# A change to a kernel

A Trainium2 kernel in Tile. Each change is traced through the code before it is run; then its result is given, and at the end why.

## The inputs

From the reference program:

~~~python
D_MODEL = 2048
BATCH = 1
SEQ = 256
DEPTH = 1
HEAD_DIM = 128
N_HEADS = D_MODEL // HEAD_DIM
N_HEADS_SB = N_HEADS // 2
N_HEADS_DIL = N_HEADS - N_HEADS_SB
D_SB = N_HEADS_SB * HEAD_DIM
D_DIL = N_HEADS_DIL * HEAD_DIM
QKV_WIDTH = 3 * (D_SB + D_DIL)
DILATED_BRANCHES = ((128, 1), (512, 4), (2048, 16))
QUERY_BLOCK = 128
D_FF = 5504
CONV_WIDTH = 3
ROPE_THETA = 10000.0
RMS_EPS = 1e-6
kernel_name = 'hybrid_stickbreaking_dilated_convffn_layer'
_drawn_inputs = setup_inputs
def setup_inputs(seed: int = 0) -> dict:
    key = jax.random.key(seed)
    ks = jax.random.split(key, 16)
    f32 = jnp.float32
    def gain(k, n):
        return 1.0 + 0.05 * jax.random.normal(k, (DEPTH, n), f32)
    return {
        'x': jax.random.normal(ks[0], (BATCH, SEQ, D_MODEL), f32),
        'pre_mix_gain': gain(ks[1], D_MODEL),
        'post_mix_gain': gain(ks[2], D_MODEL),
        'pre_ffn_gain': gain(ks[3], D_MODEL),
        'post_ffn_gain': gain(ks[4], D_MODEL),
        'w_in': jax.random.normal(ks[5], (DEPTH, D_MODEL, QKV_WIDTH), f32) * D_MODEL ** -0.5,
        'sb_out_gain': gain(ks[6], D_SB),
        'dil_out_gain': gain(ks[7], D_DIL),
        'w_out': jax.random.normal(ks[8], (DEPTH, D_SB + D_DIL, D_MODEL), f32) * (D_SB + D_DIL) ** -0.5,
        'w_up': jax.random.normal(ks[9], (DEPTH, D_MODEL, 2 * D_FF), f32) * D_MODEL ** -0.5,
        'conv_w': jax.random.normal(ks[10], (DEPTH, CONV_WIDTH, 2 * D_FF), f32) * CONV_WIDTH ** -0.5,
        'conv_b': 0.02 * jax.random.normal(ks[11], (DEPTH, 2 * D_FF), f32),
        'w_down': jax.random.normal(ks[12], (DEPTH, D_FF, D_MODEL), f32) * D_FF ** -0.5,
    }
def setup_inputs(seed=0):
    import zlib
    import numpy as np
    out = dict(_drawn_inputs(seed))
    spreads = {}
    factors = {'conv_b': 3.435}
    for name, (base, spread) in spreads.items():
        noise = np.random.default_rng([zlib.crc32(name.encode()), seed]).standard_normal(out[name].shape)
        drawn = base * np.exp(spread * noise) if base else spread * noise
        out[name] = __import__('jax').numpy.asarray(drawn.astype(out[name].dtype))
    for name, factor in factors.items():
        out[name] = (out[name] * factor).astype(out[name].dtype)
    return out
~~~

## The kernel

This version passes the check below. Parts that the changes do not touch are left out, as marked.

~~~python
from contextlib import ExitStack
import numpy as np
import concourse.bass as bass
import concourse.tile as tile
from concourse import mybir
from concourse._compat import with_exitstack
F32 = mybir.dt.float32
F32R = mybir.dt.float32r
BF16 = mybir.dt.bfloat16
AF = mybir.ActivationFunctionType
ALU = mybir.AluOpType
PSUM = bass.MemoryType.PSUM
P = 128
D = 2048
S = 256
KT = D // P
NH = 16
DFF = 5504
FT = DFF // P
EPS = 1e-6
RAW_BUFS = 5
SCALE = 128.0 ** -0.5
NEG = -1e30
C_TRI, C_LNC, C_COS, C_SIN, C_MSK, C_ID, C_END = 0, 128, 512, 768, 1024, 1280, 1408
P_PRE, P_HEAD, P_FFN, P_CW, P_CB, P_END = 0, 16, 32, 48, 48 + 258, 48 + 258 + 86
OPENING = (((0,), (0, 0)), ((1,), (0, 1)), ((1, 0), (1, 1)), ((2,), (3,), (0, 2)), ((0, 3), (1, 2)), ((1, 3),))
NPAIR = 17
LATE_PAIRS = 2
HELD = 4
SINGLE_BEHIND = (0, 2, 4, 5, 7, 9, 11, 12, 14)
def _tiles_of_ff():
    pairs, singles, k = [], [], 0
    for m in range(NPAIR):
        pairs.append((k, k + 1))
        k += 2
        if m in SINGLE_BEHIND:
            singles.append(k)
            k += 1
    assert k == FT
    return pairs, singles
PAIRS, SINGLES = _tiles_of_ff()
PLACE = {k: (m, odd) for m, pr in enumerate(PAIRS) for odd, k in enumerate(pr)}
T24_MADE = ((4, 9, 13, 14, 15, 16), (2, 5, 8, 11, 14))
T24_KEPT = [(cp, j) for cp in range(2) for j in range(NPAIR) if j not in T24_MADE[cp]]
def _down_plan(cp):
    left = list(SINGLES)
    before, behind = ((2, (13, 14, 15)), (1, (0, 2, 6, 10)))[cp]
    plan = [("one", left.pop(0)) for _ in range(before)]
    for m in range(NPAIR):
        plan.append(("pair", m))
        if m in behind:
            plan.append(("one", left.pop(0)))
    assert len(left) == HELD
    return plan + [("one", k) for k in left]
class Halves:
    def __init__(self, tiles, part=None):
        self.tiles, self.part = tiles, part
    def __getitem__(self, at):
        rows, k, *rest = at
        t = self.tiles[k // (KT // 2)]
        at = (rows, k % (KT // 2)) + (() if self.part is None else (self.part,)) + tuple(rest)
        return t[at]
class Columns:
    def __init__(self):
        self.halves = []
    def __getitem__(self, at):
        rows, t, cs = at
        h = cs.start // 1024
        assert (cs.stop - 1) // 1024 == h
        return self.halves[h][rows, t, cs.start - 1024 * h:cs.stop - 1024 * h]
@with_exitstack
def layer_kernel(ctx: ExitStack, tc: tile.TileContext, a, out: bass.AP):
    nc = tc.nc
    V, A, T, G = nc.vector, nc.scalar, nc.tensor, nc.gpsimd
    cpool = ctx.enter_context(tc.tile_pool(name="cpool", bufs=1))
    wpool = ctx.enter_context(tc.tile_pool(name="wpool", bufs=3))
    small = ctx.enter_context(tc.tile_pool(name="small", bufs=4))
    ps_mm = ctx.enter_context(tc.tile_pool(name="ps_mm", bufs=4, space=PSUM))
    ps_at = ctx.enter_context(tc.tile_pool(name="ps_at", bufs=4, space=PSUM))
    pinned = [False]
    def pin(ins):
        if pinned[0]:
            tc.keep_in_program_order(ins)
        return ins
    HALF = 1024
    LOW_AT = 80
    def load(src, w, piece=HALF):
        raws = []
        for lo in range(0, w, piece):
            n = min(piece, w - lo)
            raw = wpool.tile([P, n], F32, tag="raw", name="raw", bufs=RAW_BUFS, padded_shape=[P, HALF])
            nc.sync.dma_start(raw, src[:, lo:lo + n])
            raws.append(raw)
        return raws
    def split(raws, kind):
        return [low(raw, high(raw, kind), kind) for raw in raws]
    def high(raw, kind=None):
        at = LOW_AT if kind == "up" else 0
        wh = wpool.tile([P, at + raw.shape[1]], F32R, tag="wh", name="wh", bufs=4, padded_shape=[P, HALF + P])[:, at:]
        pin(A.copy(wh, raw))
        return wh
    def low(raw, wh, kind=None):
        at = LOW_AT if kind in ("qk", "up") else 0
        wl = wpool.tile([P, at + raw.shape[1]], F32R, tag="wl", name="wl", bufs=4, padded_shape=[P, HALF + P])[:, at:]
        pin(V.tensor_tensor(wl, raw, wh.bitcast(F32), op=ALU.subtract))
        return wh, wl
    def mm_stationary(ps, parts, h, low_first):
        lows, highs = ([(low, k) for k in range(KT)] for low in (1, 0))
        order = lows + highs if low_first else highs[:-1] + lows[:1] + highs[-1:] + lows[1:]
        for i, (low, k) in enumerate(order):
            w = parts[k // 8][low][:, k % 8 * P:(k % 8 + 1) * P]
            edge = dict(start=(i == 0), stop=(i == 2 * KT - 1), skip_group_check=True)
            if low:
                T.matmul(ps[:, 0, :], w, h[:, k, 0, :], **edge)
            else:
                T.matmul(ps, w, h[:, k, :, :], **edge)
    def mm_folded(ps, parts, h, low_first, between=None, wide=()):
# ... lines 118 to 120 left out
        for i, (low, k, part) in enumerate(order):
            w = parts[k // 8][low][:, k % 8 * P:(k % 8 + 1) * P]
            pinned[0] = between is not None
            pin(T.matmul(ps, w, h[:, k, part, :], start=(i == 0), stop=(i == 3 * KT - 1)))
            if between and i == 41:
                between()
            pinned[0] = False
            if i in wide:
                T.matmul(spare, w, h[:, k, :, :], start=True, stop=True)
    def mm_stationary_late(two, h):
        def mm(c, k, low, part, **kw):
            ps, parts = two[c]
            T.matmul(ps, parts[k // 8][low][:, k % 8 * P:(k % 8 + 1) * P], h[:, k, part, :], skip_group_check=True, **kw)
# ... lines 134 to 139 left out
        for half in range(2):
            for c in range(2):
                for k in range(half * KT // 2, (half + 1) * KT // 2):
                    mm(c, k, 0, 1, start=False, stop=(c == 0 and k == KT - 1))
        for k in range(KT // 2, KT):
            mm(1, k, 1, 0, start=False, stop=(k == KT - 1))
    def mm_moving(ps, parts, hi, lo, k0, first, last, ts=(0, 1)):
        k1 = k0
        for i, (wh, wl) in enumerate(parts):
            n = wh.shape[1] // 512
            for t in ts:
                tc_ = slice(t * P, (t + 1) * P)
                for j in range(n):
                    k = k1 + j
                    ws = wh[:, j * 512:(j + 1) * 512]
                    T.matmul(ps[t], hi[:, k, tc_], ws, start=(first and i == 0 and j == 0), stop=False)
                    T.matmul(ps[t], lo[:, k, tc_], ws, start=False, stop=False)
                for j in range(n):
                    k = k1 + j
                    T.matmul(ps[t], hi[:, k, tc_], wl[:, j * 512:(j + 1) * 512], start=False,
                             stop=(last and i == len(parts) - 1 and j == n - 1))
            k1 += n
    def rstd_of(v, n):
        l = apool.tile([P, n], F32, tag=f"rl{n}", name="rl", bufs=4)
        A.activation(l, v, AF.Ln)
        r0 = apool.tile([P, n], F32, tag=f"r0{n}", name="r0", bufs=4)
        A.activation(r0, l, AF.Exp, scale=-0.5)
        q = apool.tile([P, n], F32, tag=f"rq{n}", name="rq", bufs=4)
        V.tensor_tensor(q, r0, r0, op=ALU.mult)
        V.tensor_tensor(q, q, v, op=ALU.mult)
        V.tensor_scalar(q, q, -0.5, 1.5, op0=ALU.mult, op1=ALU.add)
        r = apool.tile([P, n], F32, tag=f"rr{n}", name="rr", bufs=4)
        V.tensor_tensor(r, r0, q, op=ALU.mult)
        return r
# ... lines 174 to 185 left out
    for j in range(FT):
        for s in range(2):
            chunks.append(("up", j, s, a["w_up"][j, s], 2048))
    raws, parts_of, between = {}, {}, {}
    LOADS, SPLITS = 2, 1
    def ahead(i, splits=SPLITS):
        if i + LOADS >= len(chunks):
            down.load(2 * (i + 1 + LOADS - len(chunks)))
        if i + 1 == len(chunks):
            down.prepare(2)
        while len(raws) < min(len(chunks), i + 1 + LOADS):
            j = len(raws)
            if j in between:
                nc.sync.dma_start(*between[j])
            raws[j] = load(chunks[j][3], chunks[j][4])
        while len(parts_of) < min(len(chunks), i + 1 + splits):
            j = len(parts_of)
            parts_of[j] = split(raws[j], chunks[j][0])
        return parts_of[i]
    A.preload_act_table_set("natural_log_exp_and_others")
    hT2 = Halves([cpool.tile([P, KT // 2, 2, S], F32R, tag=f"hT{i}", name=f"hT{i}") for i in range(2)])
    ident = cpool.tile([P, P], F32, name="ident")
    negones = cpool.tile([P, P], F32, name="negones")
    par = cpool.tile([P, P_END], F32, name="par")
    hT = [Halves(hT2.tiles, i) for i in range(2)]
    phA = tc.tile_pool(name="phA", bufs=2)
    apool = phA.__enter__()
    cst = apool.tile([P, C_END - P], F32, name="cst", bufs=1)
    gpre = small.tile([P, KT], F32, name="gpre", bufs=1, padded_shape=[P, KT + 32])
    x1 = apool.tile([P, 2, D], F32, name="x1", bufs=1)
    x1_kept = nc.dram_tensor("x1_kept", (S, D), F32, kind="Internal").ap()
    mix = [apool.tile([P, NH, S], F32R, name=f"mix{i}", bufs=1) for i in range(2)]
    mg = apool.tile([P, 2, D], F32, name="mg", bufs=1)
    gbc = apool.tile([P, D], F32, name="gbc", bufs=1)
    xt = mg.rearrange("p t d -> p (t d)").rearrange("p (k s) -> p k s", k=KT)
    def load_x(lo, hi, eng=nc.sync):
        eng.dma_start(xt[:, lo:hi, :], a["xT"][:, lo * S:hi * S].rearrange("p (k s) -> p k s", k=hi - lo))
    def split_x(lo, hi):
        for k in range(lo, hi):
            gp = gpre[:, k:k + 1]
            A.activation(hT[0][:, k, :], xt[:, k, :], AF.Copy, scale=gp)
            V.scalar_tensor_tensor(hT[1][:, k, :], xt[:, k, :], gp, hT[0][:, k, :].bitcast(F32), op0=ALU.mult, op1=ALU.subtract)
    nc.scalar.dma_start(gpre, a["par"][:, P_PRE:P_PRE + KT])
    warm = apool.tile([P, 512], BF16, tag="half", name="warm", bufs=1)
    V.memset(warm, 0.0)
    idle = ps_at.tile([P, 512], F32, tag="at", name="idle")
    for _ in range(9):
# ... lines 233 to 236 left out
    def load_opening():
        at = 0
        for names in OPENING:
            n = sum(S if len(name) == 1 else 512 for name in names)
            if n < HALF and len(opening) < 4:
                piece = apool.tile([P, n], F32, tag="opening", name="opening", bufs=2)
            else:
                piece = wpool.tile([P, n], F32, tag="raw", name="raw", bufs=RAW_BUFS, padded_shape=[P, HALF])
# ... lines 245 to 251 left out
    def high_x(k):
        pin(A.activation(hT[0][:, k, :], opening[k,], AF.Copy, scale=gpre[:, k:k + 1]))
    def low_x(k):
        pin(V.scalar_tensor_tensor(hT[1][:, k, :], opening[k,], gpre[:, k:k + 1], hT[0][:, k, :].bitcast(F32),
                                   op0=ALU.mult, op1=ALU.subtract))
    first = [None, None]
    def high_block(g, k):
        if k % 2 == 0:
            first[g] = [wpool.tile([P, HALF], F32R, tag=tag, name=tag, bufs=4, padded_shape=[P, n]) for tag, n in (("wh", HALF + P), ("wl", HALF + P))]
        c = slice(k % 2 * 512, k % 2 * 512 + 512)
        parts_of[g].append(tuple(w[:, c] for w in first[g]))
        pin(A.copy(parts_of[g][k][0], opening[g, k]))
    def low_block(g, k):
        wh, wl = parts_of[g][k]
        pin(V.tensor_tensor(wl, opening[g, k], wh.bitcast(F32), op=ALU.subtract))
# ... lines 267 to 302 left out
    tri = apool.tile([P, P], F32R, name="tri", bufs=1)
    ones = apool.tile([P, P], F32R, name="ones", bufs=1)
    gain = apool.tile([P, NH + 1], F32, name="gain", bufs=1, padded_shape=[P, P])
    eps = gain[:, NH:NH + 1]
    G.memset(eps, EPS)
    rB = apool.tile([P, 2, S], F32, name="rB", bufs=1)
    cosR = apool.tile([P, 2, S], F32, name="cosR", bufs=1)
    sinR = apool.tile([P, 2, S], F32, name="sinR", bufs=1)
    rstd1 = cpool.tile([P, 2], F32, name="rstd1", padded_shape=[P, 2 + 112])
    def along_rows(r, name, dg):
        ps = ps_at.tile([P, S], F32, tag="at", name=name)
        for t in range(2):
            V.tensor_scalar(dg[:, t, :], ident, r[t], -1.0, op0=ALU.mult, op1=ALU.mult)
            T.matmul(ps[:, t * P:(t + 1) * P], negones, dg[:, t, :], start=True, stop=True)
        return ps
    def first_norm():
        V.tensor_copy(tri, cst[:, C_TRI:C_TRI + P])
        V.tensor_scalar(ones, negones, -1.0 / P, None, op0=ALU.mult)
        ss = small.tile([P, 2], F32, tag="ssx", name="ssx", bufs=1)
        for t in range(2):
            A.activation(gbc, x1[:, t, :], AF.Square, accum_out=ss[:, t:t + 1])
        v0 = small.tile([P, 2], F32, tag="vx", name="vx", bufs=1)
        V.tensor_scalar(v0, ss, 1.0 / D, EPS, op0=ALU.mult, op1=ALU.add)
        V.tensor_copy(rstd1, rstd_of(v0, 2))
        dg = apool.tile([P, 2, P], F32, tag="half", name="diag", bufs=1)
# ... lines 328 to 335 left out
    def bank(kind):
        if not banks:
            banks.append({})
            for name in ("score0", "score1", "head0", "head1"):
                banks[0][name] = ps_at.tile([P, 512], F32, tag="at", name=name)
        n = banks[0].get(kind, 0)
        banks[0][kind] = n + 1
        return banks[0][f"{kind}{n % 2}"]
    def halved(src, n, name):
        h, l = (apool.tile([P, n], F32R, tag=name + x, name=name + x, bufs=1) for x in "hl")
        A.copy(h, src)
        V.tensor_tensor(l, src, h.bitcast(F32), op=ALU.subtract)
        return h, l
    def three(out, stationary, moving, stop):
        for i, (a_, b_) in enumerate(((0, 0), (0, 1), (1, 0))):
            T.matmul(out, stationary[a_], moving[b_], start=(i == 0), stop=(stop and i == 2), skip_group_check=True)
    def stick_head(h, qk):
        V.tensor_tensor(qk, qk, rB, op=ALU.mult)
        qs = halved(qk.rearrange("p s c -> p (s c)")[:, 0:3 * P], 3 * P, "q")
        yield
        z = bank("score")[:, 0:3 * P]
        three(z[:, 0:S], [q[:, S:3 * P] for q in qs], [q[:, 0:S] for q in qs], False)
        yield
        T.matmul(z[:, S:3 * P], qk[:, 1, P:S], qk[:, 0, P:S], start=False, stop=True, skip_group_check=True)
        edge = z.rearrange("p (n c) -> p n c", n=3)[:, 0:3:2, :]
        V.tensor_tensor(edge, edge, cst[:, C_MSK:C_MSK + 2 * P].rearrange("p (n c) -> p n c", n=2), op=ALU.add)
        e = apool.tile([P, 3 * P], F32, tag="t15", name="e", bufs=3)
# ... lines 363 to 365 left out
        sp = apool.tile([P, 3 * P], F32, tag="t15", name="sp", bufs=3)
        V.scalar_tensor_tensor(sp, z, 0.0, e, op0=ALU.max, op1=ALU.add)
        sph = apool.tile([P, 3 * P], F32R, tag="t2", name="sph", bufs=3, padded_shape=[P, 512])
        A.copy(sph, sp)
        spl = apool.tile([P, 3 * P], F32R, tag="t2", name="spl", bufs=3, padded_shape=[P, 512])
        V.tensor_tensor(spl, sp, sph.bitcast(F32), op=ALU.subtract)
        yield
        T.matmul(z, tri, sph, start=False, stop=False, skip_group_check=True)
        T.matmul(z, tri, spl, start=False, stop=False, skip_group_check=True)
        yield
        T.matmul(z[:, P:S], negones, sp[:, S:3 * P], start=False, stop=True, skip_group_check=True)
        at = apool.tile([P, 3 * P], F32, tag="atw", name="atw", bufs=3)
        A.activation(at, z, AF.Exp)
        ats = halved(at[:, 0:S], S, "at")
        yield
        v0, v1 = vts[h // 4]
        hc = slice((h % 4) * P, (h % 4 + 1) * P)
        both = bank("head")
        po, mean = both[:, 0:S], both[:, S:2 * S]
        three(po, [v0[:, i, hc] for i in range(2)], ats, False)
        yield
        T.matmul(po[:, P:S], v1[:, hc], at[:, S:3 * P], start=False, stop=True, skip_group_check=True)
        sq = apool.tile([P, S], F32, tag="sq", name="sq", bufs=1)
        A.activation(sq, po, AF.Square)
        sqs = apool.tile([P, 2, S], F32R, tag="on", name="sqs", bufs=1)
        A.copy(sqs[:, 0, :], sq)
        V.tensor_tensor(sqs[:, 1, :], sq, sqs[:, 0, :].bitcast(F32), op=ALU.subtract)
        yield
        for i in range(2):
            T.matmul(mean, ones, sqs[:, i, :], start=(i == 0), stop=(i == 1), skip_group_check=True)
        yield
        r0 = apool.tile([P, S], F32, tag="r0", name="r0", bufs=1)
        A.activation(r0, mean, AF.Ln, bias=eps)
        A.activation(r0, r0, AF.Exp, scale=-0.5)
        q = apool.tile([P, S], F32, tag="sq", name="q", bufs=1)
# ... lines 401 to 408 left out
    def dilated_head(h, qk):
        rot = apool.tile([P, 2, S], F32, tag="t2", name="rot", bufs=3)
# ... lines 411 to 415 left out
        qs = halved(qk.rearrange("p s c -> p (s c)")[:, P:4 * P], 3 * P, "q")
        yield
        yield
        z = bank("score")[:, 0:3 * P]
        T.matmul(z[:, 0:P], qk[:, 0, 0:P], qk[:, 1, 0:P], start=True, stop=True)
        three(z[:, P:3 * P], [q[:, 0:P] for q in qs], [q[:, P:3 * P] for q in qs], True)
        sm = apool.tile([P, 3 * P], F32, tag="t15", name="sm", bufs=3)
        m = apool.tile([P, 2], F32, tag="m", name="m", bufs=4)
        den = apool.tile([P, 2], F32, tag="den", name="den", bufs=4)
# ... lines 425 to 428 left out
        for t, cs in ((0, slice(0, P)), (1, slice(P, 3 * P))):
            A.activation(sm[:, cs], sm[:, cs], AF.Exp, bias=m[:, t:t + 1], accum_out=den[:, t:t + 1])
        yield
        yield
        pt = bank("score")[:, 0:3 * P]
        for i in range(3):
            T.transpose(pt[:, i * P:(i + 1) * P], sm[:, i * P:(i + 1) * P], ident)
        at = apool.tile([P, 3 * P], F32, tag="atw", name="atw", bufs=3)
        A.copy(at, pt)
        yield
        yield
        vt = vts[h // 4]
        hc = slice((h % 4) * P, (h % 4 + 1) * P)
# ... lines 442 to 446 left out
        hs = apool.tile([P, 2], F32, tag="hs", name="hs", bufs=4)
        for t in range(2):
            jk = apool.tile([P, P], BF16, tag="sq", name="jk", bufs=1, padded_shape=[P, 512])
            A.activation(jk, po[:, t, :], AF.Square, accum_out=hs[:, t:t + 1])
        v = apool.tile([P, 2], F32, tag="hv", name="hv", bufs=4)
        e2 = apool.tile([P, 2], F32, tag="e2", name="e2", bufs=4)
# ... lines 453 to 455 left out
        on = apool.tile([P, 2, P], F32, tag="on", name="on", bufs=1, padded_shape=[P, 2, S])
        for t in range(2):
            V.tensor_scalar(on[:, t, :], po[:, t, :], r[:, t:t + 1], None, op0=ALU.mult)
        yield
        yield
        for t in range(2):
            T.transpose(pt[:, t, :], on[:, t, :], ident)
# ... lines 463 to 466 left out
    class Rows:
        def __init__(self, dst, name, blocks=4):
            self.dst = dst
            self.ss = small.tile([P, 2, blocks], F32, tag="ss" + name, name="ss" + name, bufs=1)
        def squares(self, ps, t, c):
            if phB:
                jk = phB.tile([P, 512], BF16, tag="cv0", name="jkd", bufs=1)[:, 0:ps.shape[-1]]
            else:
                jk = apool.tile([P, 512], BF16, tag="jks", name="jks", bufs=1)[:, 0:ps.shape[-1]]
            pin(A.activation(jk, ps, AF.Square, accum_out=self.ss[:, t, c:c + 1]))
        def take(self, ps, t, c):
            cs = slice(c * 512, (c + 1) * 512)
            pin(V.scalar_tensor_tensor(self.dst[:, t, cs], ps, -0.5, gbc[:, cs], op0=ALU.mult, op1=ALU.mult))
        def mean(self, t, n=4):
            v = small.tile([P, 1], F32, tag="rv", name="rv")
            jk = small.tile([P, n], F32, tag="rj", name="rj", padded_shape=[P, 5])
            pin(V.tensor_scalar(jk, self.ss[:, t, 0:n], 1.0 / D, EPS, op0=ALU.mult, op1=ALU.add, accum_out=v))
            r0 = small.tile([P, 1], F32, tag="rr", name="rr")
            pin(A.activation(r0, v, AF.Ln))
            pin(A.activation(r0, r0, AF.Exp, scale=-0.5))
            return v, r0
        def newton(self, v, r0, scale=None):
            q = small.tile([P, 1], F32, tag="rq", name="rq")
            pin(V.scalar_tensor_tensor(q, r0, v, r0, op0=ALU.mult, op1=ALU.mult))
            if scale is not None:
                r1 = small.tile([P, 1], F32, tag="rr", name="rr")
                pin(A.mul(r1, r0, scale))
                r0 = r1
            r = small.tile([P, 1], F32, tag="rs", name="rs")
            pin(V.scalar_tensor_tensor(r, q, 3.0, r0, op0=ALU.subtract, op1=ALU.mult))
            return r
    def second_norm():
        ps = ps_at.tile([P, S], F32, tag="at", name="r2ps")
        for t in range(2):
            pin(T.matmul(ps[:, t * P:(t + 1) * P], negones, pair[:, t, :], start=True, stop=True))
        V.tensor_scalar(r2B, ps, -0.5, None, op0=ALU.mult)
    active = []
    def step():
        for _ in range(2):
            for gen in list(active):
                if next(gen, "end") == "end":
                    active.remove(gen)
# ... lines 509 to 515 left out
    LATE = 2
    gate = [None]
    pair = None
    def convolved(ps, p, s):
# ... lines 520 to 522 left out
        V.tensor_tensor(u, ps, r2B, op=ALU.mult)
        cv = phB.tile([P, S], F32, tag=f"cv{s}", name="cv", bufs=1)
# ... lines 525 to 530 left out
        else:
# ... lines 532 to 537 left out
            m, odd = PLACE[p]
            y = waiting if m == NPAIR - 2 else pair
            V.tensor_tensor(y[:, 2 * odd:2 * odd + 2, :], gate[0], cv, op=ALU.mult)
            if odd == 1 and m < NPAIR - LATE_PAIRS:
                block_sums(y, y[:, 4:7])
                yh, yl = (yp[m][:, i, :, :] for i in range(2))
                A.copy(yh, y)
                V.tensor_tensor(yl, y, yh.bitcast(F32), op=ALU.subtract)
    def block_sums(y, sums):
        a11, a21, a12, a22 = (y[:, j, :] for j in range(4))
        s1, s2, s4 = (sums[:, j, :] for j in range(3))
        V.tensor_tensor(s1, a22, a21, op=ALU.subtract)
        V.tensor_tensor(a21, a11, a21, op=ALU.subtract)
        V.scalar_tensor_tensor(s2, s1, -1.0, a11, op0=ALU.mult, op1=ALU.subtract)
        V.tensor_tensor(s4, a12, s2, op=ALU.add)
    def late_pair(m, y, pieces):
        block_sums(y, pair[:, 4:7, :])
        for src, lo, hi in pieces:
            yh, yl = (yp[m][:, i, lo:hi, :] for i in range(2))
            A.copy(yh, src)
            V.tensor_tensor(yl, src, yh.bitcast(F32), op=ALU.subtract)
    class Down:
        AHEAD = 3
        SHUT = 13
        PAIR = (
            ("Rb", ((1, 0, 0), (3, 6, 512))),
            ("Ra", ((2, 2, 0),)),
            ("T13", ((5, 4, 0), (7, 1, 512))),
            ("T24", ((6, 5, 0), (4, 3, 512))),
        )
        ONE = ((4, 1, 0), (3, 0, 512), (2, 0, 0), (8, 1, 512))
        def __init__(self):
            self.units, self.tiles, self.presums, self.summed = [], [], [], []
            kept = [nc.dram_tensor(f"{n}_kept", (2, NPAIR, 2, P, HALF // 2), F32, kind="Internal").ap() for n in ("t13", "t24")]
            self.sums13, self.sums24, self.ticks = [], [], 0
            for cp in range(2):
                at = 0
                for kind, j in _down_plan(cp):
                    first = len(self.tiles)
                    w = lambda lo, hi: a["w_dn"][cp, :, at + lo:at + hi]
                    if kind == "one":
                        self.tiles.append(w(0, 1024))
                        self.units.append((cp, "one", j, first, self.ONE))
                        at += 1024
                        continue
                    t13, t24 = (k[cp, j] for k in kept)
                    self.tiles += [w(0, 1024), t13, w(1024, 1536)]
                    self.sums13.append((t13, w(0, 1024), a["w_12"][cp, j]))
                    if (cp, j) in T24_KEPT:
                        self.tiles.append(t24)
                        self.sums24.append((t24, w(512, 1536), t13))
                    for what, prods in self.PAIR:
                        self.units.append((cp, what, j, first, prods))
                    at += 1536
            self.raws, self.parts = [], []
            self.slots = {("ring", i): -1 for i in range(RAW_BUFS)}
            self.done = 0
            self.left = {}
            for i, u in enumerate(self.units):
                for bank, _, _ in u[4]:
                    last = bank == 8 and i >= len(self.units) - HELD
                    for key in ((1, 8, 0), (1, 8, 256)) if last else ((u[0], bank),):
                        self.left[key] = self.left.get(key, 0) + 1
            self.begun = set()
        def copy_blocks(self, kept, blocks):
            tc.keep_in_program_order(nc.sync.dma_start(kept.rearrange("o p c -> p o c"), blocks.rearrange("p (o c) -> p o c", o=2)))
        def add_block(self, to, block):
            flat = lambda t: t if t.shape[-1] == 2048 else t.rearrange("(r x) c -> r (x c)", x=4)
            tc.keep_in_program_order(G.dma_start(flat(to), flat(block), accum_op=ALU.add, max_dma_last_dim=8192))
        def presum(self):
            tick = self.ticks
            self.ticks += 1
            n, odd = divmod(tick, 2)
            if n < len(self.sums13):
                t13, blocks, b12 = self.sums13[n]
                if odd:
                    self.add_block(t13[0], b12)
                    self.add_block(t13[1], b12)
                else:
                    self.copy_blocks(t13, blocks)
                return
            tick -= 2 * len(self.sums13)
            for n, (t24, blocks, t13) in enumerate(self.sums24):
                at = tick - 3 * n
                if at == 0:
                    self.copy_blocks(t24, blocks)
                elif at == 1:
                    self.add_block(t24[0], t13[0])
                elif at == 2:
                    self.add_block(t24[1], t24[0])
        def room_for(self, slot):
            kind, i = slot
            if kind == "ring":
                return wpool.tile([P, HALF], F32, tag="raw", name="raw", bufs=RAW_BUFS)
            if kind == "four":
                return four[:, i, :]
            if kind == "pair":
                return phB.tile([P, HALF], F32, tag="pair", name="rawp", bufs=1, padded_shape=[P, 11 * P])
            return phB.tile([P, HALF], F32, tag=f"yp{i}", name="rawy", bufs=1, padded_shape=[P, 14 * P])
        def load(self, n):
# ... lines 638 to 651 left out
                self.raws.append(raw)
        def prepare(self, n):
            while len(self.parts) < min(len(self.units), n):
                cp, what, j, first, _ = self.units[len(self.parts)]
                self.done = first
                self.load(first + len(self.slots))
                assert len(self.raws) >= min(len(self.tiles), first + (1 if what == "one" else 4))
                if what == "one":
                    one = self.raws[first]
                    self.parts.append(low(one, high(one)))
                    continue
                kept = (cp, j) in T24_KEPT
                rb, t13, b21 = self.raws[first:first + 3]
                t24 = self.raws[first + 3] if kept else b21
                src = {"T13": t13, "T24": t24, "Rb": rb, "Ra": b21[:, 512:]}[what]
                self.parts.append(low(src, high(src)))
                if what == "Rb" and not kept:
                    pin(V.tensor_tensor(b21[:, 0:512], t13[:, 0:512], rb[:, 512:], op=ALU.add))
                elif what == "Ra" and not kept:
                    pin(V.tensor_tensor(b21[:, 512:], b21[:, 0:512], b21[:, 512:], op=ALU.add))
        def multiply(self, u, prods=None, lo=0, hi=512):
            cp, what, j, _, every = self.units[u]
            wh, wl = self.parts[u]
            for bank, row, c in every if prods is None else prods:
                if what == "one":
                    n = SINGLES.index(j)
                    yh, yl = (y[:, n, row * P:(row + 1) * P] for y in yt)
                else:
                    yh, yl = (yp[j][:, i, row, :] for i in range(2))
                key = (cp, bank) if hi - lo == 512 else (cp, bank, lo)
                ps = self.ps[key[1:]]
                self.left[key] -= 1
                cs = slice(c + lo, c + hi)
                T.matmul(ps, yh, wh[:, cs], start=key not in self.begun, stop=False, skip_group_check=True)
                T.matmul(ps, yl, wh[:, cs], start=False, stop=False, skip_group_check=True)
                T.matmul(ps, yh, wl[:, cs], start=False, stop=True, skip_group_check=True)
                self.begun.add(key)
        def combine(self, cp):
            if cp:
                us = phB.tile([P, 3 * 512], F32, tag=f"yp{NPAIR - LATE_PAIRS - 1}", name="us", bufs=1, padded_shape=[P, 14 * P])
                u0, u1, u2 = (us[:, i * 512:(i + 1) * 512] for i in range(3))
                u3 = fg[:, 1, 1536:2048]
            else:
                u0, u1, u2, u3 = (fg[:, i % 2, i // 2 * 512:i // 2 * 512 + 512] for i in range(4))
            ps = {b: self.ps[b,] for b in range(1, 9)}
            def add(to, p, u, op=ALU.add):
                tc.keep_in_program_order(V.tensor_tensor(to, p, u, op=op))
            tc.keep_in_program_order(A.copy(u0, ps[1]))
            add(ps[2], ps[2], u0)
            yield
            add(u1, ps[6], u0)
            add(u2, ps[5], u1)
            yield
            add(ps[3], ps[3], u2, ALU.subtract)
            add(u1, ps[7], u1)
            if cp == 0:
                add(u3, ps[5], u1)
                yield
            add(ps[4], ps[4], u1)
            if cp == 1:
                add(u3, ps[5], u1)
            add(u3 if cp else ps[8], ps[8], u3, ALU.subtract)
            yield
        CLOSED = {2: (0, 0), 3: (0, 1), 4: (1, 0), 8: (1, 1)}
        def squares(self, cp, bank, lo=0, hi=512):
            t, c = self.CLOSED[bank]
            rows.squares(self.ps[(bank,) if hi - lo == 512 else (bank, lo)], t, 2 * cp + c + (1 if lo else 0))
        def take(self, cp, bank, lo=0, hi=512, eng=V):
            t, c = self.CLOSED[bank]
            ps = self.ps[(bank,) if hi - lo == 512 else (bank, lo)]
            cs = slice((2 * cp + c) * 512 + lo, (2 * cp + c) * 512 + hi)
            if eng is V:
                pin(V.scalar_tensor_tensor(fg[:, t, cs], ps, -0.5, gbc[:, cs], op0=ALU.mult, op1=ALU.mult))
            else:
                pin(A.mul(fg[:, t, cs], ps, -0.5))
                pin(eng.tensor_tensor(fg[:, t, cs], fg[:, t, cs], gbc[:, cs], op=ALU.mult))
        def run(self):
            n = len(self.units) // 2
            last_pair = max(u for u in range(n) if self.units[u][1] != "one")
            closing = (8, 3, 4, 2)
            for cp in range(2):
                self.ps = {(b,): ps_at.tile([P, 512], F32, tag="at", name=f"p{b}") for b in ((1, 6, 7, 5) if cp else (5, 7, 6, 1))}
                self.ps |= {(b,): ps_mm.tile([P, 512], F32, tag="mm", name=f"p{b}") for b in ((2, 3, 8, 4) if cp else (4, 3, 2, 8))}
                for u in range(cp * n, (cp + 1) * n - (HELD if cp else 0)):
                    if u == 0:
                        self.slots |= {("four", i): -1 for i in range(4)}
                    elif u == 6:
                        late_pair(NPAIR - 1, pair, [(pair, 0, 7)])
                    elif u == 26:
                        late_pair(NPAIR - 2, waiting, [(waiting, 0, 4), (pair[:, 4:7, :], 4, 7)])
                        self.slots["pair", 0] = -1
                    what, j = self.units[u][1:3]
                    if cp == 0 and what == "Rb" and j == self.SHUT:
                        for i in range(4):
                            del self.slots["four", i]
                    elif cp == 0 and what == "Rb" and j == NPAIR - 1:
                        open_columns()
                    elif cp == 1 and what == "Rb" and 1 <= j < NPAIR - LATE_PAIRS:
                        self.slots["yp", j - 1] = -1
                    pinned[0] = True
                    self.prepare(u + 1 + self.AHEAD)
                    pinned[0] = False
                    if u == n - 1:
                        for b in closing:
                            self.multiply(u, [x for x in self.ONE if x[0] == b])
                            self.squares(0, b)
                            self.take(0, b)
                    else:
                        self.multiply(u)
                    since = u - cp * n - last_pair
                    if since == -2:
                        if cp:
                            fg.halves.append(cpool.tile([P, 2, D // 2], F32, tag="hT1", name="fg1", padded_shape=[P, 4, D // 2]))
                        combining = self.combine(cp)
                        next(combining)
                    if since in (0, 1, 2):
                        next(combining)
            u = 2 * n - HELD
            pinned[0] = True
            self.prepare(2 * n)
            next(combining)
            pinned[0] = False
            held = range(u, 2 * n)
            last = fg[:, 1, 1536:2048]
            self.ps |= {(8, lo): ps_at.tile([P, 256], F32, tag="at", name="p9") for lo in (0, 256)}
            x1s = []
            for h in range(4):
                x1s.append(wpool.tile([P, HALF], F32, tag="raw", name="x1b", bufs=RAW_BUFS, padded_shape=[P, HALF]))
                nc.sync.dma_start(x1s[h], x1_kept[h // 2 * P:(h // 2 + 1) * P, h % 2 * HALF:(h % 2 + 1) * HALF])
            x1p = [ps_at.tile([P, 512], F32, tag="at", name="x1p") for _ in range(2)]
            def put(t, lo, hi, r, eng=V, store=nc.sync):
                x = x1s[2 * t + lo // HALF][:, lo % HALF:(hi - 1) % HALF + 1]
                if t == 0 and lo >= HALF:
                    x = x1p[lo // 512 - 2][:, lo % 512:(hi - 1) % 512 + 1]
                if t == 1 and eng is V:
                    x = x1q[lo // 512][:, lo % 512:(hi - 1) % 512 + 1]
                if eng is G:
                    pin(G.tensor_tensor(fg[:, t, lo:hi], fg[:, t, lo:hi], x, op=ALU.add))
                else:
                    pin(V.scalar_tensor_tensor(fg[:, t, lo:hi], fg[:, t, lo:hi], r, x, op0=ALU.mult, op1=ALU.add))
                if store is not None:
                    store.dma_start(out[t * P:(t + 1) * P, hi - 512 if eng is G else lo:hi], fg[:, t, hi - 512 if eng is G else lo:hi])
            def products(bank, lo=0, hi=512, some=held):
                for v in some:
                    self.multiply(v, [x for x in self.ONE if x[0] == bank], lo, hi)
            x1q = {}
            def move(c):
                x1q[c] = ps_mm.tile([P, 512], F32, tag="mm", name="x1q")
                pin(A.copy(x1q[c], x1s[2 + c // 2][:, c % 2 * 512:c % 2 * 512 + 512]))
            def park(i):
                pin(A.copy(x1p[i], x1s[1][:, i * 512:(i + 1) * 512]))
            pinned[0] = True
            products(2, some=held[:-1])
            for lo in (0, 256):
                products(8, lo, lo + 256, held[:1])
            products(2, some=held[-1:])
            self.squares(1, 2)
            self.take(1, 2, eng=G)
            move(1)
            park(0)
            for lo in (0, 256):
                p9 = self.ps[8, lo]
                pin(V.tensor_tensor(p9, p9, last[:, lo:lo + 256], op=ALU.add))
            products(3)
# ... lines 816 to 847 left out
    for i, (kind, p, s, _, w) in enumerate(chunks):
        parts = ahead(i, 0 if (kind, p, s) == ("out", 3, 3) else SPLITS)
        if kind == "v":
            if s == 0:
                pool, tag = (ps_at, "at") if p == 1 else (ps_mm, "mm")
                mm["v", p] = [pool.tile([P, 512], F32, tag=tag, name="mmv") for _ in range(2)]
# ... lines 854 to 860 left out
            else:
                mm_moving(mm["v", p], parts, hT[0], hT[1], 4 * s, s == 0, s == 3)
            if s == 3 and p > 0:
                late = LATE if p == 1 else 0
        if kind in ("v", "qk") and late is not None:
            if late == 0:
# ... lines 867 to 869 left out
                for g in gs:
                    if g < 2:
                        v0 = apool.tile([P, 2, 512], F32R, tag="vt", name="vs")
                        v1 = apool.tile([P, 512], F32, tag="opening", name="v1", bufs=2, padded_shape=[P, 768])
# ... lines 874 to 879 left out
                    vts[g] = apool.tile([P, 2, 512], F32, tag="vt", name="vt")
# ... lines 881 to 887 left out
        elif kind == "qk":
            ps = ps_mm.tile([P, 2, S], F32, tag="mm", name="mmqk")
            mm_stationary(ps, parts, hT2, s)
            if s == 0:
                qk = apool.tile([P, 2, S], F32, tag="qk", name="qk", bufs=2)
            half = apool.tile([P, S], F32, tag="half", name="half", bufs=1)
# ... lines 894 to 898 left out
        elif kind == "out":
            if s == 0:
                mm["out", p] = [ps_mm.tile([P, 512], F32, tag="mm", name="mmo") for _ in range(2)]
                if rows is None:
                    nc.sync.dma_start(gbc, a["gpost"][0:1, :].partition_broadcast(P))
                    rows = Rows(mg, "o")
            if p == 3 and s == 2:
                held = parts
                continue
# ... lines 908 to 913 left out
            else:
# ... lines 915 to 918 left out
                def square(t, *cs):
                    for c in cs:
                        sq.squares(x1[:, t, col(c)], t, c)
                def keep(t):
                    nc.sync.dma_start(x1_kept[t * P:(t + 1) * P, :], x1[:, t, :])
                pts = {}
                col = lambda c: slice(c * 512, (c + 1) * 512)
                def update(t, c, lo=0, hi=512):
                    cs = slice(c * 512 + lo, c * 512 + hi)
                    pin(V.scalar_tensor_tensor(x1[:, t, cs], mg[:, t, cs], r[t], x1[:, t, cs], op0=ALU.mult, op1=ALU.add))
                def turn(t, b):
                    if b not in pts:
                        pool, tag = (ps_mm, "mm") if b in (4, 5) else (ps_at, "at")
                        pts[b] = pool.tile([P, 2, S], F32, tag=tag, name="pth")
                    for j in range(2):
                        k = 2 * b + j
                        pin(T.transpose(pts[b][:, j, t * P:(t + 1) * P], x1[:, t, k * P:(k + 1) * P], ident))
                def highs(b):
                    for j in range(2):
                        k = 2 * b + j
                        gp = par[:, P_FFN + k:P_FFN + k + 1]
                        pin(A.activation(hT[0][:, k, :], pts[b][:, j, :], AF.Copy, scale=gp))
                def lows(b):
                    for j in range(2):
                        k = 2 * b + j
                        gp = par[:, P_FFN + k:P_FFN + k + 1]
                        pin(V.scalar_tensor_tensor(hT[1][:, k, :], pts[b][:, j, :], gp, hT[0][:, k, :].bitcast(F32),
                                                   op0=ALU.mult, op1=ALU.subtract))
                for t in range(2):
# ... lines 948 to 955 left out
                    if t == 0:
                        for c in range(4):
                            update(0, c)
                        hs = [high(raw, "up") for raw in raws[i + 1]]
                        up0.append(low(raws[i + 1][0], hs[0], "up"))
                        hs.append(high(raws[i + 2][0], "up"))
                        square(0, 0)
                square(0, 1)
# ... lines 964 to 970 left out
                for b in range(2, 4):
                    turn(1, b)
                    highs(b)
                hs.append(high(raws[i + 2][1], "up"))
                update(1, 3)
                up0.append(low(raws[i + 1][1], hs[1], "up"))
                parts_of[i + 1] = up0
                for b in range(4, 6):
# ... lines 979 to 988 left out
                square(1, 0, 1)
                hs.append(high(raws[i + 3][0], "up"))
                square(1, 2, 3)
                hs.append(high(raws[i + 3][1], "up"))
                lows(2)
                lows(3)
                parts_of[i + 2] = [low(raws[i + 2][0], hs[2], "up")]
                for b in range(4, 8):
                    lows(b)
                parts_of[i + 2].append(low(raws[i + 2][1], hs[3], "up"))
                vs = [sq.mean(t) for t in range(2)]
                parts_of[i + 3] = [low(raws[i + 3][0], hs[4], "up")]
                rs = [sq.newton(*v) for v in vs]
                parts_of[i + 3].append(low(raws[i + 3][1], hs[5], "up"))
                keep(0)
                keep(1)
                pinned[0] = False
                phA.__exit__(None, None, None)
                phB = ctx.enter_context(tc.tile_pool(name="phB", bufs=2))
                pair_and_late = phB.tile([P, 11, P], F32, tag="pair", name="pair", bufs=1)
                pair, waiting = pair_and_late[:, 0:7, :], pair_and_late[:, 7:11, :]
                yt = [phB.tile([P, len(SINGLES), S], F32R, name=f"yt{i}", bufs=1) for i in range(2)]
                yp = [phB.tile([P, 2, 7, P], F32R, tag=f"yp{m}", name=f"yp{m}", bufs=1) for m in range(NPAIR - LATE_PAIRS)]
        else:
            ps = ps_mm.tile([P, S], F32, tag="mm", name="mmu", padded_shape=[P, 512])
            if p == 0 and s == 0:
                held = [(ps, parts)]
                continue
            if p == 0:
                held.append((ps, parts))
                mm_stationary_late(held, hT2)
                r2B = cpool.tile([P, S], F32, name="r2B")
                for t in range(2):
                    tc.keep_in_program_order(V.tensor_scalar(pair[:, t, :], ident, rs[t], -1.0, op0=ALU.mult, op1=ALU.mult))
                continue
            if p == 1 and s == 0:
                mm_folded(ps, parts, hT2, s, second_norm)
                for c in range(2):
                    convolved(held[c][0], 0, c)
            elif p == 1:
                spare = ps_at.tile([P, 512], F32, tag="at", name="spare")
                mm_folded(ps, parts, hT2, s, wide=(8, 40))
            else:
                mm_folded(ps, parts, hT2, s)
            convolved(ps, p, s)
        if kind == "qk" and s == 0 or kind == "out":
            if kind == "qk":
                ahead(i, 2)
            step()
        if i >= 7:
            down.presum()
    fg = Columns()
    late = cpool.tile([P, LATE_PAIRS, 2, 7, P], F32R, tag="hT1", name="yl", padded_shape=[P, LATE_PAIRS, 2, 8, P])
    yp += [late[:, i, :, :, :] for i in range(LATE_PAIRS)]
    four = cpool.tile([P, 4, HALF], F32, tag="hT0", name="four")
    def open_columns():
        nonlocal gbc
        room = cpool.tile([P, 4, D // 2], F32, tag="hT0", name="room")
        fg.halves.append(room[:, 0:2, :])
        gbc = room[:, 2:4, :].rearrange("p a b -> p (a b)")
        nc.sync.dma_start(gbc, a["gpost"][1:2, :].partition_broadcast(P))
    rows = Rows(fg, "d", 5)
    tc.keep_in_program_order(A.preload_act_table_set("natural_log_exp_and_others"))
    down.run()
def _constants():
    f32 = np.float32
    c = np.zeros((P, C_END), f32)
    i = np.arange(P)
    c[:, C_ID:C_ID + P] = np.eye(P, dtype=f32)
    c[:, C_TRI:C_TRI + P] = np.where(i[:, None] >= i[None, :], f32(-1), f32(0))
    q, k = np.arange(S)[:, None], np.arange(S)[None, :]
    d = q - k
    n = np.zeros((S, S), np.int64)
    for window, dil in ((128, 1), (512, 4), (2048, 16)):
        n += (d >= 0) & (d % dil == 0) & (d // dil <= window // dil)
    ln = np.where(n > 0, np.log(np.maximum(n, 1)), NEG).astype(f32)
    c[:, C_LNC:C_LNC + P] = ln[:P, :P]
    c[:, C_LNC + P:C_LNC + 3 * P] = ln[P:, :]
    inv = f32(10000.0) ** (-np.arange(0, P, 2, dtype=f32) / f32(P))
    ang = np.arange(S, dtype=f32)[None, :] * inv[:, None].astype(f32)
    c[:, C_COS:C_COS + S] = np.concatenate([np.cos(ang), np.cos(ang)], 0)
    c[:, C_SIN:C_SIN + S] = np.concatenate([-np.sin(ang), np.sin(ang)], 0)
    c[:, C_MSK:C_MSK + 2 * P] = np.tile(np.where(i[:, None] >= i[None, :], f32(NEG), f32(0)), 2)
    return c
def _laid_out(inp):
    x = np.asarray(inp["x"])[0]
    w_in = np.asarray(inp["w_in"])[0]
    blk = w_in.reshape(KT, P, 48, P).transpose(2, 1, 0, 3)
    q = np.concatenate([blk[0:8], blk[24:32]], 0)
    k = np.concatenate([blk[8:16], blk[32:40]], 0)
    wv = w_in.reshape(4, 4, P, 12, 512).transpose(3, 0, 2, 1, 4)
    cols = lambda v, n: np.asarray(v).reshape(n, P).T
    heads = np.concatenate([np.asarray(inp["sb_out_gain"])[0], np.asarray(inp["dil_out_gain"])[0]])
    par = np.concatenate([
        cols(inp["pre_mix_gain"], KT), cols(heads, NH), cols(inp["pre_ffn_gain"], KT),
        np.asarray(inp["conv_w"])[0].reshape(3, 2 * FT, P).transpose(2, 1, 0).reshape(P, 6 * FT),
        cols(inp["conv_b"], 2 * FT)], 1)
    dn = np.asarray(inp["w_down"])[0].reshape(FT, P, 4, 512)
    blocks = []
    for cp in range(2):
        for kind, j in _down_plan(cp):
            k0, k1 = PAIRS[j] if kind == "pair" else (j, j)
            order = ((k0, 0), (k1, 1), (k1, 0)) if kind == "pair" else ((j, 0), (j, 1))
            blocks += [dn[k, :, 2 * cp + c] for k, c in order]
    n_dn = 2 * FT - NPAIR
    w_dn = np.stack(blocks).reshape(2, n_dn, P, 512).transpose(0, 2, 1, 3).reshape(2, P, n_dn * 512)
    w_12 = np.stack([dn[k0, :, 2 * cp + 1] for cp in range(2) for k0, _ in PAIRS]).reshape(2, NPAIR, 32, 2048)
    w_v = np.concatenate([wv[4:6], wv[10:12]], 0).reshape(4, 4, P, 2048)
    xT = x.T.reshape(KT, P, S)
# ... lines 1098 to 1114 left out
def kernel(**inputs):
    import concourse.bacc as bacc
    from concourse.bass_utils import run_bass_kernel_spmd
    nc = bacc.Bacc("TRN2", target_bir_lowering=False, num_devices=1, dynamic_dma_scratch_size=256)
    arrays = _laid_out(inputs)
    aps = {n: nc.dram_tensor(f"in_{n}", v.shape, F32, kind="ExternalInput").ap() for n, v in arrays.items()}
    out = nc.dram_tensor("out_0", (S, D), F32, kind="ExternalOutput").ap()
    with tile.TileContext(nc) as tc:
        layer_kernel(tc, aps, out)
    r = run_bass_kernel_spmd(nc, [{f"in_{n}": v for n, v in arrays.items()}], core_ids=[0])
    return np.asarray(r.results[0]["out_0"]).reshape(1, S, D)
~~~

## The check

Each version is built for the chip and then run in the instruction-level simulator with its race detector on. The run must end, and the outputs must be finite and agree with the reference within bounds. A version can fail by a data race, a semaphore race, a deadlock, NaN or inf, wrong values, a read of memory that it has not written, or a refusal by the build. The simulator fills memory that was never written with NaN and refuses most reads of bytes that still belong to an earlier tile. Tile gives a tile its slot at its first write; tiles of one tag take their slots in the order in which the code first writes them, while other ready work may be reordered; a deadlock over slots is found when the kernel is built. The race detector takes semaphore waits and drains, with what follows from them, as order. Queue order serves between TensorE's matmuls and transposes, except in the row-tile case below; on another engine it does not order a compute instruction's write after an earlier compute instruction's read, whatever the distance. It also counts as data races, when nothing orders them, two engines on one PSUM bank and 32-partition quadrant, reads included; two matmuls from different row tiles of one tiling mode into one bank and quadrant; and two Pool instructions in which different Q7 cores both read or both write the same 16 partitions, the cores being counted from each operand's start partition. A wait on an engine's compute instruction covers its earlier compute instructions. Most reads of SBUF or PSUM bytes last written under another tensor's name are refused, padding included.

## Change 1, to the kernel above

~~~diff
--- before.py
+++ after.py
@@ -40,7 +40,7 @@
     return pairs, singles
 PAIRS, SINGLES = _tiles_of_ff()
 PLACE = {k: (m, odd) for m, pr in enumerate(PAIRS) for odd, k in enumerate(pr)}
-T24_MADE = ((4, 9, 13, 14, 15, 16), (2, 5, 8, 11, 14))
+T24_MADE = ((4, 9, 13, 14, 15), (2, 5, 8, 11))
 T24_KEPT = [(cp, j) for cp in range(2) for j in range(NPAIR) if j not in T24_MADE[cp]]
 def _down_plan(cp):
     left = list(SINGLES)
@@ -586,7 +586,7 @@
                     if (cp, j) in T24_KEPT:
                         self.tiles.append(t24)
                         self.sums24.append((t24, w(512, 1536), t13))
-                    for what, prods in self.PAIR:
+                    for what, prods in self.PAIR[2:] + self.PAIR[:2] if j == NPAIR - 1 else self.PAIR:
                         self.units.append((cp, what, j, first, prods))
                     at += 1536
             self.raws, self.parts = [], []
@@ -697,11 +697,14 @@
             def add(to, p, u, op=ALU.add):
                 tc.keep_in_program_order(V.tensor_tensor(to, p, u, op=op))
             tc.keep_in_program_order(A.copy(u0, ps[1]))
+            add(u1, ps[6], u0)
+            yield
             add(ps[2], ps[2], u0)
-            yield
-            add(u1, ps[6], u0)
+            if cp == 1:
+                yield
             add(u2, ps[5], u1)
-            yield
+            if cp == 0:
+                yield
             add(ps[3], ps[3], u2, ALU.subtract)
             add(u1, ps[7], u1)
             if cp == 0:
@@ -759,12 +762,12 @@
                     else:
                         self.multiply(u)
                     since = u - cp * n - last_pair
-                    if since == -2:
+                    if since == -1:
                         if cp:
                             fg.halves.append(cpool.tile([P, 2, D // 2], F32, tag="hT1", name="fg1", padded_shape=[P, 4, D // 2]))
                         combining = self.combine(cp)
                         next(combining)
-                    if since in (0, 1, 2):
+                    if since in ((0,) if cp else (0, 1, 2)):
                         next(combining)
             u = 2 * n - HELD
             pinned[0] = True
@@ -1035,7 +1038,7 @@
             if kind == "qk":
                 ahead(i, 2)
             step()
-        if i >= 7:
+        for _ in range(0 if i < 7 else 2 if i % 16 == 0 and kind == "up" else 1):
             down.presum()
     fg = Columns()
     late = cpool.tile([P, LATE_PAIRS, 2, 7, P], F32R, tag="hT1", name="yl", padded_shape=[P, LATE_PAIRS, 2, 8, P])
~~~

### Trace

1. Hunks.
- `T24_MADE`: (0,16) and (1,14) become kept. This touches `T24_KEPT`, `sums24`, `t24_kept` in DRAM and `self.tiles`.
- Unit order: pair 16 becomes T13, T24, Rb, Ra for both cp, touching banks 1 to 7 and the `open_columns()` trigger.
- `combine`: `add(u1, ps[6], u0)` moves ahead of `add(ps[2], ps[2], u0)`, and the yields move.
- `run`: the combine starts at `since == -1`; cp 1 steps only at 0.
- `presum`: two ticks on "up" chunks with `i % 16 == 0`.

2. Unit indices. Each cp has 9 singles and 68 pair units, so n = 77.
- cp 0: 2 singles, pairs 0 to 13 at u 2 to 57, single 58, pair 14 at 59 to 62, single 63, pair 15 at 64 to 67, single 68, pair 16 at 69 to 72, held singles 73 to 76.
- cp 1: 1 + 4 singles before pair 16, which again sits at offsets 69 to 72.
- `last_pair` = 72. In the new order T13 = 69, T24 = 70, Rb = 71 (since −1), Ra = 72 (since 0).

3. Is pair 16 kept in both cp? In `prepare`, an unkept pair builds T24 in `b21` during Rb and Ra, so T24 first would read it unbuilt. 16 is now absent from `T24_MADE[0]` and was never in `T24_MADE[1]`. With `kept` true, `t24 = self.raws[first + 3]` and both adds are skipped, so the four units are independent.

4. Are the presum ticks enough? `sums13` has 34 entries, or 68 ticks. Before, 34 − 11 = 23 pairs were kept, needing 68 + 69 = 137 ticks. Now 25 are kept, needing 143.
- The lines that build the early chunks are left out. The shapes give "v" 4 × 4 = 16 (`w_v`), "qk" 16 × 2 = 32, "out" 4 × 4 = 16, "up" 86: 150 in all.
- Chunks i = 7 to 149 number 143. Three `continue` lines skip the tick: out (3,2), up (0,0), up (0,1). That leaves 140, against 137 needed before.
- The opening handles `parts_of[g]` for g = 0, 1, partly out of view, and lines 854 to 860 and 908 to 913 may hold further skips, so 140 is an upper figure.
- "up" covers i = 64 to 149. Multiples of 16 are 64, 80, 96, 112, 128, 144. Chunk 64 is up (0,0) and continues, so 5 ticks are added: 145 against 143.
- The old slack of 3 falls to 2. Three unseen skips would leave the last add of (1,16) undone; the printed lines show none. An opening that removed chunks would shift the multiples, and that is not visible either.

5. Timing of the sums. (0,16) is entry 12 of `sums24` (cp 0 keeps 0–3, 5–8, 10–12, 16, so index 11), done at ticks 68 + 33 to 68 + 35, long before `run`. Its source `t13` finished by tick 33. The last entry, (1,16), takes ticks 140 to 142 and is loaded at the end of cp 1. Two ticks in one chunk can issue a copy and an accumulate close together. The Trainium skill, "DMA: Bandwidth & Descriptors", says an accumulating DMA needs the earlier DMA's semaphore. The accesses are named DRAM tensor slices with a read-after-write that Tile's tracking orders, independent of the spacing.

6. Bank completion in the new order. T13 writes 5 and 7, T24 writes 6 and 4, Rb writes 1 and 3, Ra writes 2; singles write 4, 3, 2, 8.
- At since −1 (after Rb), banks 1, 5, 6 and 7 are final. Segment one reads `ps[1]` and `ps[6]`: both complete.
- The VectorE read-modify-writes `ps[2] += u0` and so on leave the written-bits set, so later `start=False` matmuls accumulate on top. The Trainium skill, "PSUM — Partial Sum Buffer", states that VectorE writes do not alter the bits. Every bank that `combine` touches was started at pair 0 or earlier through `key not in self.begun`.

7. cp 0 yields. The segments are:
- (copy, u1), run at u 71;
- (ps2 add, u2), at u 72;
- (ps3, u1, u3), at u 73;
- (ps4, ps8), at u 74.

That is four `next` calls, at since −1, 0, 1, 2, against four yields. All end before the closing at u = 76. The arithmetic is unchanged, since u1 depends only on ps6 and u0.

8. Does `fg.halves` exist for cp 0? `open_columns()` fires on Rb of pair 16, now u 71, at the top of the trip. `combine` first runs at the bottom of the same trip, so `fg[:, ...]` indexes a filled list. `room` takes tag "hT0" with bufs 1 from `four`, whose slots were deleted at Rb of pair 13 (u 54). The last `four` loads are within a few tiles of pair 12's end, so their readers are traced before u 71. u0 is written by `A.copy` before any read; u1 = `fg[:,1,0:512]`, u2 and u3 are written before they are read. `take` overwrites them only at u 76.

9. cp 1 yields. The segments are:
- (copy, u1), at since −1;
- (ps2 add), at since 0, the last trip, as the range ends at offset 72;
- (u2, ps3, u1, ps4, u3, u3 = ps8 − u3), at the `next(combining)` after `prepare(2 * n)`.

That is three calls against three yields, and the last segment reaches the final `yield`. `last` is written before `p9 + last`. Before, since −2 and 0 plus the final call also gave three.

10. "hT1" slot for `fg1`. It follows `late`, which holds yp[15] and yp[16]. Its first write is u3 in the final segment, after Ra of pair 16 has been traced. `us` takes tag "yp14"; pair 14's readers end earlier, and slots are handed out only for j − 1 ≤ 13. No cycle appears.

11. Raw slots. (0,16) now needs four tiles, with five ring slots. `prepare` runs `load(first + len(self.slots))`. The slots for cp 0 at that point are ring 5 plus "pair", so 6 ≥ 4 and the assert holds. `self.done = first` stays fixed through all four units, so the reordering frees nothing early. `load` is left out, so its slot choice cannot be followed. (1,14) has many "yp" slots. Tags "wh" and "wl" (bufs 4, AHEAD 3) see the same allocation count; Ra is 512 wide in a padded slot.

12. New engine neighbours. `A.copy(u0, ps[1])` reads bank 1 and VectorE then reads bank 6, a different tile, waiting on u0. Each add has one PSUM tile as input, and the second operand is in SBUF. `add(ps[2], ...)` follows Ra's matmuls on bank 2 and precedes the singles' matmuls; Tile orders both by dependency on tile p2. In cp 1, the held products on banks 2 and 3 wait on the VectorE adds in the same way.

13. Weighing. No fault follows from the printed lines. Step 5 first named (0,16) entry 12; index 11 is right. The open risks, in rank: too few ticks for (1,16) (unwritten or unfinished `t24_kept`), then a slot deadlock in the unseen `load`. The riskiest new access is the T24 read of pair (0,16) ahead of Rb, closed by `t24 = self.raws[first + 3] if kept else b21` with the tick count of 145 against 143. The forecast is a pass.

Verdict before the run: it passes the check (chance of passing: 77 in 100).

### Result

The version passed the check.

## Why change 1 passed

A near version produced NaN or inf:

~~~text
NonfiniteError: t24_kept has 131072 nan elements, 100%
~~~

From that version to this one:

~~~diff
--- before.py
+++ after.py
@@ -1039,5 +1039,5 @@
                 ahead(i, 2)
             step()
-        if i >= 7:
+        for _ in range(0 if i < 7 else 2 if i % 16 == 0 and kind == "up" else 1):
             down.presum()
     fg = Columns()
~~~

The rule comes from the code: `presum` builds one step of the DRAM sums per call, and every kept pair must be finished before `down.run()` loads it. `sums13` takes 2 × 34 = 68 ticks and each `sums24` entry takes 3. The shorter `T24_MADE` raises the kept pairs from 23 to 25, so the need goes from 137 to 143 ticks. The last entry, (1,16), is copied at tick 68 + 3 × 24 = 140 and added at 141 and 142.

With `if i >= 7:` there are at most 140 calls (ticks 0 to 139): 143 chunks less three `continue` lines, the chunk total being inferred from shapes. That covered 137 in the original kernel. In the near version `self.copy_blocks(t24, blocks)` is never issued for the last entry. The message fits: 131072 = 2 × 128 × 512, one pair's slice of `t24_kept`, all NaN. It does not name the pair; (1,16) is likely.

The line `2 if i % 16 == 0 and kind == "up" else 1` adds a tick at i = 80, 96, 112, 128 and 144 (64 continues first), giving 145 against 143. On a chip the near version would multiply stale DRAM contents (not run); the simulator pass settles nothing there.

The trace in hindsight. Step 4 decided it: 143 ticks needed, 140 without the doubling, 145 with it; all recount. Step 13 ranked the tick shortage for (1,16) first, yet attached the 145-against-143 count to (0,16), whose sums end at tick 103 and do not depend on it. Step 4 inferred the early chunk counts from shapes. Step 8 ("within a few tiles of pair 12's end") and step 11 rested on the left-out `load`. The pass settles both open doubts for this build: at least 143 ticks ran, and no slot deadlock arose.

To carry over. When a change adds entries to work that is issued one step per trip of another loop, as `presum` is, count the steps now needed against the trips that reach the call, less those that `continue` first. A shortfall leaves the last entry (or entries) unwritten or unfinished, silently at build time.
